# A change to a kernel

A Trainium2 kernel in Tile. Each change is traced through the code before it is run; then its result is given, and at the end why.

## The inputs

From the reference program:

~~~python
D_MODEL = 2048
BATCH = 1
SEQ = 256
DEPTH = 1
POOL_WIDTH = D_MODEL // 2
POOL_WINDOWS = (2, 4, 8, 16)
N_POOL_GROUPS = len(POOL_WINDOWS)
POOL_GROUP = POOL_WIDTH // N_POOL_GROUPS
N_Q_HEADS = 16
N_KV_HEADS = 4
GROUP = N_Q_HEADS // N_KV_HEADS
HEAD_DIM = D_MODEL // N_Q_HEADS
NSA_WIDTH = N_Q_HEADS * HEAD_DIM
KV_WIDTH = N_KV_HEADS * HEAD_DIM
CMP_BLOCK = 32
CMP_STRIDE = 16
CMP_HIDDEN = 2 * HEAD_DIM
SEL_BLOCK = 64
N_SEL = 16
WINDOW = 512
Q_BLOCK = 128
ROPE_THETA = 10000.0
EPS = 1e-6
NEG = -1e30
FORCE = 1e6
N_BRANCHES = 2
IN_SPLITS = (POOL_WIDTH, POOL_WIDTH, NSA_WIDTH, KV_WIDTH, KV_WIDTH, KV_WIDTH, KV_WIDTH,
             KV_WIDTH, KV_WIDTH, NSA_WIDTH, 3 * N_Q_HEADS)
D_IN = sum(IN_SPLITS)
CHUNK = 64
N_MEM = 256
N_BRANCH = 3
D_CONV = D_MODEL // 2
CONV_WIDTH = 31
ATTN_HEAD_DIM = 64
D_ATTN = D_MODEL // 2
N_ATTN_HEADS = D_ATTN // ATTN_HEAD_DIM
LEFT_CHUNKS = 8
BAND = LEFT_CHUNKS + 1
MAX_REL = 256
N_MEM_HEADS = 4
D_MEM = D_MODEL // 2
def setup_inputs(seed=0):
    out = dict(first_inputs(seed))
    for name, value in second_inputs(seed + 1).items():
        if name != "x":
            out[name + "_2"] = value
    return out
def setup_inputs(seed=0):
    import zlib
    import numpy as np
    out = dict(_drawn_inputs(seed))
    spreads = {}
    factors = {'cmp_pe_k': 8.0,
     'cmp_w1_k': 2.922,
     'cmp_w2_k': 2.794,
     'cmp_pe_v': 6.514,
     'b_merge': 8.0,
     'mem_norm_g_2': 8.0,
     'gate_b_2': 4.125,
     'conv_b_2': 14.578,
     'conv_ln_b_2': 29.385,
     'rel_bias_2': 25.253,
     'ffn_conv_b_2': 11.954,
     'conv_ln_g_2': 8.0,
     'ffn_norm_g_2': 4.615}
    for name, (base, spread) in spreads.items():
        noise = np.random.default_rng([zlib.crc32(name.encode()), seed]).standard_normal(out[name].shape)
        drawn = base * np.exp(spread * noise) if base else spread * noise
        out[name] = __import__('jax').numpy.asarray(drawn.astype(out[name].dtype))
    for name, factor in factors.items():
        out[name] = (out[name] * factor).astype(out[name].dtype)
    return out
~~~

## The kernel

This version passes the check below. Parts that the changes do not touch are left out, as marked.

~~~python
from collections import deque
import numpy as np
import concourse.bass as bass
import concourse.tile as tile
from concourse import mybir
from concourse._compat import with_exitstack
F32 = mybir.dt.float32
F32R = mybir.dt.float32r
AF = mybir.ActivationFunctionType
ALU = mybir.AluOpType
AX = mybir.AxisListType
D, T, EPS, NEG = 2048, 256, 1e-6, -1e30
KT = D // 128
DFF = 5632
FF_A, FF_B = 24, 20
NSA_SCALE = 128 ** -0.5
MEM_SCALE = 256 ** -0.5
POOL_LEAD = 4
GATE_LEAD = 4
QM_AT = (0, 0, 2, 4)
PARAMS = [("norm_w", 16), ("pool_scale", 8), ("b_merge", 32), ("final_norm_w", 16),
          ("mix_norm_g_2", 16), ("mem_norm_g_2", 16), ("gate_b_2", 48), ("conv_w_2", 248),
          ("conv_b_2", 8), ("conv_ln_g_2", 8), ("conv_ln_b_2", 8), ("ffn_norm_g_2", 16),
          ("ffn_conv_w_2", 264), ("ffn_conv_b_2", 88), ("final_norm_g_2", 16),
          ("cmp_pe_k", 32), ("cmp_pe_v", 32)]
CONSTS = [("ident", 128), ("ones", 128), ("cm", 256), ("kcm", 32), ("rowv", 2), ("cos", 256),
          ("sin", 256), ("kcos", 16), ("ksin", 16), ("pinv", 64)]
def _offsets(spec):
    o, r = 0, {}
    for n, w in spec:
        r[n] = (o, o + w)
        o += w
    return r, o
POFF, NPAR = _offsets(PARAMS)
COFF, NCON = _offsets(CONSTS)
class Strip:
    def __init__(self, grans, act, epi, mode="ws", pre=None):
        self.grans, self.act, self.epi, self.mode, self.pre = grans, act, epi, mode, pre
        self.nkt, self.end = sum(n for _, n in grans), None
class Builder:
    RAW, HL, NR, NF, OWN, AHEAD, RUN, LIMIT, FILL, TAPS, WARM = 3, 4, 21, 28, 8, 2, 6, 1000, -600, 2, 4
    def __init__(self, ctx, tc, ins, out):
        self.tc, self.nc, self.i, self.out = tc, tc.nc, ins, out
        pool = lambda name, bufs, **k: ctx.enter_context(tc.tile_pool(name=name, bufs=bufs, **k))
        self.one = pool("one", 1)
        self.tmp = pool("tmp", 2)
        self.ps = pool("ps", 2, space=bass.MemoryType.PSUM)
        self.dr = pool("dr", 1, space=bass.MemoryType.DRAM)
        ctx.enter_context(tc.manual_schedule())
        self.rfree = deque(self.one.tile([128, 2, 512], F32R, name=f"R{i}") for i in range(self.NR))
        self.ffree = deque(self.one.tile([128, 2, 256], F32, name=f"F{i}") for i in range(self.NF))
        self.shared = {
            "A": deque(self.ps.tile([128, 512], F32, name=f"A{i}", bufs=1) for i in range(3)),
            "ps": deque(self.ps.tile([128, 2, 512], F32, name=f"ps{i}", bufs=1) for i in range(2)),
            "O": deque([self.ps.tile([128, 512], F32, name="O", bufs=1)])}
        self.epis, self.run, self.bg, self.fill = [], [], deque(), deque()
        self.cur, self.held, self.acc = None, {}, []
        self.spent = dict(pe=0, dve=0, act=0)
        self.behind = dict(dve=0, act=0)
        self.step, self.next_turn = 0, 0
        self.n = 0
    def rp(self):
        while not self.rfree:
            yield
        return self.rfree.popleft()
    def rps(self, n):
        while len(self.rfree) < n:
            yield
        return [self.rfree.popleft() for _ in range(n)]
    def fp(self):
        while len(self.ffree) <= self.OWN:
            yield
        return self.ffree.popleft()
    def detach(self, page):
        h = self.held[id(self.cur)]
        self.held[id(self.cur)] = [x for x in h if x is not page]
        return page
    def keep(self):
        while not self.ffree:
            yield
        return self.ffree.popleft()
    def own(self):
        while not self.ffree:
            yield
        p = self.ffree.popleft()
        self.held.setdefault(id(self.cur), []).append(p)
        return p
    def free(self, *pages):
        for p in pages:
            h = self.held.get(id(self.cur), [])
            if any(p is x for x in h):
                self.held[id(self.cur)] = [x for x in h if x is not p]
            (self.rfree if p.dtype == F32R else self.ffree).append(p)
    def t(self, tag, shape, bufs=2, dt=F32):
        self.n += 1
        return self.tmp.tile(shape, dt, tag=tag, name=f"{tag}_{self.n}", bufs=bufs)
    def get(self, kind):
        while not self.shared[kind]:
            yield
        return self.shared[kind].popleft()
    def put(self, kind, *tiles):
        self.shared[kind].extend(tiles)
    def cost(self, engine, ap, per, fixed):
        n = 1
        for d in ap.shape[1:]:
            n *= d
        self.spent[engine] += n * per + fixed
    def act(self, out, in_, f=AF.Copy, **k):
        self.cost("act", out, 0.83, 90 + 90 * sum(not isinstance(k.get(x, 0.0), float) for x in ("scale", "bias")))
        return self.nc.scalar.activation(out, in_, f, **k)
    def tt(self, out, a, b, op):
        self.cost("dve", out, 1.04, 130)
        return self.nc.vector.tensor_tensor(out, a, b, op=op)
    def mul(self, out, a, b):
        return self.tt(out, a, b, ALU.mult)
    def add(self, out, a, b):
        return self.tt(out, a, b, ALU.add)
    def stt(self, out, a, s, b, op0, op1):
        self.cost("dve", out, 1.04, 130)
        return self.nc.vector.scalar_tensor_tensor(out, a, s, b, op0=op0, op1=op1)
    def ts(self, out, a, s1, s2=None, op0=ALU.mult, op1=None):
        self.cost("dve", out, 0.52, 130)
        if op1 is None:
            return self.nc.vector.tensor_scalar(out, a, s1, None, op0=op0)
        return self.nc.vector.tensor_scalar(out, a, s1, s2, op0=op0, op1=op1)
    def addmax(self, out, a, b, mx):
        self.cost("dve", out, 1.04, 130)
        return self.nc.vector.tensor_tensor_reduce(out, a, b, scale=1.0, scalar=-3e38, op0=ALU.add,
                                                   op1=ALU.max, accum_out=mx)
    def reduce(self, out, a, op):
        self.cost("dve", a, 1.04, 70)
        return self.nc.vector.tensor_reduce(out, a, AX.X, op)
    def recip(self, out, a):
        self.cost("dve", out, 8.3, 60)
        return self.nc.vector.reciprocal(out, a)
    def mm(self, out, l, r, start, stop):
        self.cost("pe", out, 0.42 if r.dtype == F32R and r.shape[-1] * len(r.shape) >= 256 else 1.67, 0)
        return self.nc.tensor.matmul(out, l, r, start=start, stop=stop, skip_group_check=True)
    def mm3(self, out, lh, ll, rh, rl, start=True, stop=True):
        self.mm(out, lh, rl, start, False)
        self.mm(out, ll, rh, False, False)
        self.mm(out, lh, rh, False, stop)
    def tr(self, out, in_, n=128):
        self.cost("pe", out, 1.67, 0)
        return self.nc.tensor.transpose(out, in_, self.ident[0:n, 0:n])
    def split(self, hi, lo, src, scale=None):
        if scale is None:
            self.act(hi, src)
            self.tt(lo, src, hi, ALU.subtract)
        else:
            self.act(hi, src, scale=scale)
            self.stt(lo, src, scale, hi, ALU.mult, ALU.subtract)
    def splitp(self, page, src, scale=None):
        self.split(page[:, :, 0:256], page[:, :, 256:512], src, scale)
    def splitg(self, page, src, gains):
        for f in range(2):
            self.act(page[:, f, 0:256], src[:, f, :], scale=gains[:, f:f + 1])
        for f in range(2):
            self.stt(page[:, f, 256:512], src[:, f, :], gains[:, f:f + 1], page[:, f, 0:256], ALU.mult, ALU.subtract)
    def bc2(self, ap):
        return ap[:, None, :].to_broadcast([128, 2, 256])
    def par(self, n, a=0, b=None):
        o, e = POFF[n]
        return self.params[:, o + a:(e if b is None else o + b)]
    def con(self, n, p=128):
        o, e = COFF[n]
        return self.consts[0:p, o:e]
    def dma(self, out, in_):
        return self.nc.sync.dma_start(out, in_)
    def job(self, g):
        self.epis.append(g)
    def room(self, limit=None):
        limit = self.LIMIT if limit is None else limit
        return all(self.behind[e] + self.spent[e] - self.spent["pe"] < limit for e in self.behind)
    def advance(self, g):
        self.cur = g
        try:
            next(g)
            return True
        except StopIteration:
            self.free(*self.held.pop(id(g), []))
            return False
        finally:
            self.cur = None
    def round(self, force=0):
        self.step += 1
        self.epis = [g for g in self.epis if self.advance(g)]
        run, self.run, ok = self.run, [], True
        for g in run:
            ok = force or ok and self.room()
            if not ok or self.advance(g):
                self.run.append(g)
        if self.bg and len(self.run) < self.RUN and (force or self.room()):
            g = self.bg.popleft()
            if self.advance(g):
                self.run.append(g)
        for _ in range(self.TAPS):
            if not self.fill or not (force == 2 or self.room(self.FILL)):
                break
            self.fill = deque(g for g in list(self.fill)[:2] if self.advance(g)) + deque(list(self.fill)[2:])
        for e in self.behind:
            self.behind[e] = max(0, self.behind[e] + self.spent[e] - self.spent["pe"])
        self.spent = dict.fromkeys(self.spent, 0)
    def drain(self, cond):
        n = 0
        while not cond():
            self.round(2 if n > 8 or not (self.run or self.bg) else 1)
            n += 1
            assert n < 501, "a job waits for ever"
    def turn(self, gap=2):
        while self.step < self.next_turn:
            yield
        self.next_turn = self.step + gap
    def stream(self, strips):
        steps, grans = [], []
        def granules(ss):
            for s in ss:
                kt = 0
                for ap, n in s.grans:
                    yield s, ap, n, kt
                    kt += n
        def order():
            for s in strips:
                if isinstance(s, Strip):
                    yield from granules([s])
                else:
                    runs = [granules(x) for x in s[:2]]
                    for i in s[2]:
                        yield next(runs[i])
        for s, ap, n, kt in order():
            for k0 in range(0, n, 4):
                m = min(4, n - k0)
                steps.append((s, len(grans), k0, m, kt + k0, k0 + m >= n))
            grans.append((ap, n))
        raw, hl, loaded, done = {}, {}, 0, 0
        def load(most):
            nonlocal loaded
            while loaded < min(len(grans), most) and loaded - done < self.RAW:
                ap, n = grans[loaded]
                r = raw[loaded] = self.t("raw", [128, 8, 256], self.RAW)
                if loaded:
                    self.dma(r[:, 0:n, :], ap)
                else:
                    self.dma(r[:, 0:4, :], ap[:, 0:4, :])
                    self.dma(r[:, 4:8, :], ap[:, 4:8, :])
                loaded += 1
        def split(j):
            nonlocal done
            s, g, k0, m, _, end = steps[j]
            h = self.t("hi", [128, 4, 256], self.HL, F32R)
            l = self.t("lo", [128, 4, 256], self.HL, F32R)
            if j % 6 == 5:
                self.act(h[:, 0:m, :], raw[g][:, k0:k0 + m, :])
                self.nc.gpsimd.tensor_tensor(l[:, 0:m, :], raw[g][:, k0:k0 + m, :], h[:, 0:m, :], op=ALU.subtract)
            else:
                self.split(h[:, 0:m, :], l[:, 0:m, :], raw[g][:, k0:k0 + m, :])
            hl[j] = h, l
            if end:
                del raw[g]
                done = g + 1
        for j in range(self.RAW):
            self.start_loads(j)
            load(j + 1)
        self.start_loads(self.RAW)
        for j in range(self.AHEAD):
            self.round()
            split(j)
        ended = None
        for j, (s, g, k0, m, kt, _) in enumerate(steps):
            if j + self.AHEAD < len(steps):
                split(j + self.AHEAD)
                load(len(grans))
            if kt == 0:
                self.drain(lambda: self.shared["ps"])
                s.ps = self.shared["ps"].popleft()
                if s.pre:
                    self.job(s.pre())
            self.drain(lambda: all(s.act(kt + q) is not None for q in range(m)))
            h, l = hl.pop(j)
            ps = s.ps
            for q in range(m):
                k = kt + q
                first, last = k == 0, k == s.nkt - 1
                x = s.act(k)
                if s.mode == "ws":
                    for f in range(2):
                        c = slice(f * 128, f * 128 + 128)
                        if last:
                            self.mm(ps[:, f, 0:256], l[:, q, c], x[:, 0:256], False, False)
                        self.mm(ps[:, f, :], h[:, q, c], x, first, last)
                        if not last:
                            self.mm(ps[:, f, 0:256], l[:, q, c], x[:, 0:256], False, False)
                elif s.mode == "as":
                    for f in range(2):
                        c = f * 128
                        self.mm(ps[:, f, 0:256], x[:, c:c + 128], h[:, q, :], first, False)
                        self.mm(ps[:, f, 0:256], x[:, c:c + 128], l[:, q, :], False, False)
                        self.mm(ps[:, f, 0:256], x[:, 256 + c:384 + c], h[:, q, :], False, last)
                else:
                    if last:
                        self.mm(ps[0:60, 0, 0:256], x[:, 0:60], l[:, q, :], False, False)
                    self.mm(ps[0:120, 0, 0:256], x, h[:, q, :], first, last)
                    if not last:
                        self.mm(ps[0:60, 0, 0:256], x[:, 0:60], l[:, q, :], False, False)
            if ended is not None:
                self.job(ended)
                ended = None
            self.round()
            if kt + m == s.nkt:
                ended = s.epi(ps)
                if s.end:
                    s.end()
        self.job(ended)
        self.drain(lambda: not (self.epis or self.run or self.bg or self.fill))
    def sum2(self, ps):
        t = yield from self.own()
        self.act(t, ps[:, :, 256:512])
        y = yield from self.own()
        self.add(y, ps[:, :, 0:256], t)
        self.free(t)
        self.put("ps", ps)
        return y
    def accsq(self, acc, first, src, gains=None):
        if first:
            q = acc
        else:
            q = yield from self.own()
        if gains is None:
            self.act(q, src, AF.Square)
        else:
            for f in range(2):
                self.act(q[:, f, :], src[:, f, :], AF.Square, scale=gains[:, f:f + 1])
        if not first:
            self.add(acc, acc, q)
            self.free(q)
    def sums(self, acc):
        p = yield from self.get("A")
        for i in range(2):
            for f in range(2):
                self.mm(p[:, i:i + 1], acc[:, f, i * 128:i * 128 + 128], self.ones[:, 0:1], f == 0, f == 1)
        self.free(acc)
        if any(acc is a for a in self.acc):
            self.acc = []
        return p
    def rstd(self, r, p, n, mid=None):
        v, q = self.t("nv", [128, 2], 1), self.t("nq", [128, 2], 1)
        if mid is not None:
            self.mul(q, p[:, 0:2], mid)
            self.mul(q, q, mid)
        self.ts(v, p[:, 0:2] if mid is None else q, 1.0 / n, EPS, ALU.mult, ALU.add)
        self.put("A", p)
        self.newton(r, q, v)
    def newton(self, r, q, v):
        self.act(q, v, AF.Sqrt)
        self.recip(r, q)
        self.mul(q, r, r)
        self.mul(q, q, v)
        self.ts(q, q, -0.5, 1.5, ALU.mult, ALU.add)
        self.mul(r, r, q)
    def spread(self, r, pause=True):
        dp = yield from self.own()
        d = dp[:, 0, :]
        for i in range(2):
            self.ts(d[:, i * 128:i * 128 + 128], self.ident, r[:, i:i + 1])
        p = yield from self.get("A")
        if pause:
            yield
        self.mm(p[:, 0:256], self.ones, d, True, True)
        self.free(dp)
        return p
    def rr(self, r):
        t = yield from self.keep()
        p = yield from self.spread(r)
        self.act(t[:, 0, :], p[:, 0:256])
        self.act(t[:, 1, :], p[:, 0:256], scale=0.5)
        self.put("A", p)
        return t
    def setup(self):
        nc = self.nc
        self.params = self.one.tile([128, NPAR], F32, name="params")
        self.consts = self.one.tile([128, NCON], F32, name="consts")
        self.small = self.one.tile([128, 124], F32, name="small")
        self.ident, self.ones = self.con("ident"), self.con("ones")
        a, b = POFF["mem_norm_g_2"]
        nc.scalar.dma_start(self.params[:, a:b], self.i["params"][:, a:b])
        P, A = self.ffree[-1].rearrange("p a b -> p (a b)"), self.shared["A"][0]
        nc.vector.memset(P, 0.0)
        nc.scalar.activation(self.small[:, 0:2], P[:, 0:2], AF.Copy)
        for _ in range(self.WARM):
            self.nc.tensor.matmul(A, P[:, 0:128], P, start=True, stop=True)
        nc.scalar.dma_start(self.params[:, 0:a], self.i["params"][:, 0:a])
        nc.scalar.dma_start(self.params[:, b:], self.i["params"][:, b:])
    def start_loads(self, j):
        if j < 3:
            for p in ((0, 1), (2, 3), (4, 5, 6, 7))[j]:
                self.dma(self.mem_pages[p], self.i["memT"][p])
        else:
            self.dma(self.consts, self.i["consts"])
    def mem_start(self):
        self.memS = [None] * 8
        self.rm = None
        self.mem_pages = pages = [self.ffree.popleft() for _ in range(8)]
        def g():
            for p in range(8):
                r = self.rfree.popleft()
                self.splitg(r, pages[p], self.par("mem_norm_g_2", 2 * p, 2 * p + 2))
                self.memS[p] = r
                if p % 2:
                    yield
            acc = yield from self.fp()
            for p in range(8):
                yield from self.accsq(acc, p == 0, pages[p])
                self.free(pages[p])
                yield
            p = yield from self.sums(acc)
            yield
            rm = self.small[:, 114:116]
            self.rstd(rm, p, D)
            yield
            self.rrm = yield from self.rr(rm)
            self.rm = rm
        self.job(g())
    def x_start(self):
        self.S1 = [None] * 8
        def g():
            wg = [(yield from self.fp()), (yield from self.fp())]
            for a in range(2):
                v = wg[a].rearrange("p a b -> p (a b)")[:, 0:384].rearrange("p (k n) -> p k n", k=8)
                self.dma(v, self.i["w_br"][a])
                wg[a] = (wg[a], v)
            yield
            for a in range(2):
                self.mul(wg[a][1], wg[a][1],
                         self.par("norm_w", 8 * a, 8 * a + 8)[:, :, None].to_broadcast([128, 8, 48]))
            acc = yield from self.fp()
            pg, tk = None, None
            xs = {}
            for p in range(9):
                if p < 8:
                    xs[p] = yield from self.fp()
                    self.dma(xs[p], self.i["xT"][p])
                    yield
                if p:
                    x = xs.pop(p - 1)
                    r = yield from self.rp()
                    self.splitg(r, x, self.par("norm_w", 2 * p - 2, 2 * p))
                    yield from self.accsq(acc, p == 1, x)
                    if pg is None:
                        pg = yield from self.get("O")
                    for f in range(2):
                        k = 2 * (p - 1) + f
                        for i in range(2):
                            self.mm(pg[:, i * 48:i * 48 + 48], x[:, f, i * 128:i * 128 + 128],
                                    wg[k // 8][1][:, k % 8, :], k == 0 and i == 0, k == 15)
# ... lines 455 to 470 left out
            G = self.gates = self.small[:, 2:98].rearrange("p (i n) -> p i n", i=2)
            for i in range(2):
                self.act(G[:, i, :], pg[:, i * 48:i * 48 + 48], AF.Tanh, scale=rh[:, i:i + 1])
            self.put("O", pg)
            yield
# ... lines 476 to 486 left out
    def kact(self, pages):
        return lambda k: None if pages[k // 2] is None else pages[k // 2][:, k % 2, :]
    def mem_strips(self):
        self.kd = [self.dr.tile([128, 2, 256], F32, name=f"kd{h}") for h in range(4)]
        self.vd = [self.dr.tile([128, 2, 256], F32, name=f"vd{h}") for h in range(4)]
        def kepi(h):
            def g(ps):
                y = yield from self.sum2(ps)
                while self.rm is None:
                    yield
                yield
                self.mul(y, y, self.bc2(self.rrm[:, 0, :]))
                yield
                self.dma(self.kd[h], y)
            return g
        def vepi(h):
            def g(ps):
                y = yield from self.own()
                for i in range(2):
                    self.act(y[:, i, :], ps[:, i, 0:256], scale=self.rm[:, i:i + 1])
                self.put("ps", ps)
                yield
                self.dma(self.vd[h], y)
                if h == 3:
                    self.free(*self.memS)
            return g
# ... lines 513 to 516 left out
    def block1_strips(self):
# ... lines 518 to 520 left out
        def strip(epi, mode="ws", act=s1, pre=None):
            j = pos[0]
            pos[0] += 1
            return Strip([(w[j, g], 8) for g in range(2)], act, epi, mode, pre)
        out = []
        self.kb = {}
# ... lines 527 to 555 left out
        def cmp_act(which):
            def a(k):
                if self.kb.get((which, 0), 0) < 2:
                    return None
                pg = self.kb[which][k // 8]
                c = (k % 8) * 120
                return pg.rearrange("p a b -> p (a b)")[:, c:c + 120]
            return a
        self.cmp_ready = 0
        def cmp_epi(which):
            def g(ps):
# ... lines 567 to 579 left out
                z = a[:, 0:128].rearrange("p (f n) -> p f n", f=2)[:, :, 0:60]
                self.act(th, z, AF.Tanh, scale=0.5)
                self.stt(th, th, 1.0, z, ALU.add, ALU.mult)
                self.act(hT[:, :, 0:60], th, scale=0.5)
                self.put("A", a)
                w2p = yield from self.fp()
# ... lines 586 to 590 left out
                if which == "k":
# ... lines 592 to 607 left out
                    self.kcS = self.one.tile([128, 4, 2, 16], F32R, name="kcS")
# ... lines 609 to 628 left out
        def rope(ps, dst):
# ... lines 630 to 642 left out
            for f in range(2):
                self.tt(dst(f)[1], z[:, f, :], dst(f)[0], ALU.subtract)
        def k_epi(br, j):
            def g(ps):
                if br == j == 0:
                    self.K = yield from self.rps(4)
                while self.K is None:
                    yield
                sl = slice(br * 256, br * 256 + 256)
                yield from rope(ps, lambda f: (self.K[2 * j + f][:, 0, sl], self.K[2 * j + f][:, 1, sl]))
            return g
# ... lines 654 to 656 left out
        def v_split(page, ps, r):
            for i in range(2):
                self.act(page[:, i, 0:256], ps[:, i, 0:256], scale=r[:, i:i + 1])
            for i in range(2):
                self.stt(page[:, i, 256:512], ps[:, i, 0:256], r[:, i:i + 1], page[:, i, 0:256], ALU.mult, ALU.subtract)
            self.put("ps", ps)
        self.v_split = v_split
        def v_epi(br, j):
            def g(ps):
                page = yield from self.rp()
                v_split(page, ps, self.r1)
                self.V[br][j] = page
                yield
            return g
# ... lines 671 to 673 left out
        def q_epi(s):
            def g(ps):
                page = yield from self.rp()
                yield from rope(ps, lambda f: (page[:, f, 0:256], page[:, f, 256:512]))
                self.Q[s] = page
            return g
        def sg_epi(s):
            def g(ps):
                y = yield from self.sum2(ps)
                yield
                self.mul(y, y, self.bc2(self.rr1[:, 1, :]))
                yield
                page = yield from self.fp()
                self.act(page, y, AF.Tanh)
                yield
                self.stt(page, page, 1.0, y, ALU.add, ALU.mult)
                self.SG[s] = page
                self.bg.extend(self.nsa_jobs(s))
# ... lines 692 to 696 left out
        def pool_epi(c):
            gr, half = c // 2, c % 2
            def g(ps):
# ... lines 700 to 728 left out
                m, win = gt, 2 << gr
                self.stt(m, a[:, 16:272], 1.0 / win, u, ALU.mult, ALU.subtract)
                self.mul(a[:, 0:16], a[:, 16:32], self.con("pinv")[:, gr * 16:gr * 16 + 16])
                self.tt(m[:, 0:16], a[:, 0:16], u[:, 0:16], ALU.subtract)
                yield
                pg = self.PL[gr]
# ... lines 735 to 737 left out
        def mix_act(gr):
            return lambda k: (None if self.PL[gr] is None or self.PL[gr][1] < 2
                              else self.PL[gr][0][:, k, :])
# ... lines 741 to 755 left out
        def mix(gr):
            return Strip([(self.i["w_mix"][gr], 2)], mix_act(gr), mix_epi(gr))
# ... lines 758 to 763 left out
        def gate_epi(s, c, name, rr, key):
            def g(ps):
                y = yield from self.sum2(ps)
                yield
                self.mul(y, y, self.bc2(rr()[:, 1, :]))
                yield
                for f in range(2):
                    b = c + 2 * s + f
                    self.act(y[:, f, :], y[:, f, :], AF.Tanh, bias=self.par(name, b, b + 1))
                self.GT[key, s] = self.detach(y)
            return g
# ... lines 775 to 808 left out
        def kgran(w, s, n=2):
            return [(w[s, g], 8) for g in range(n)]
# ... lines 811 to 827 left out
        self.x1d = [self.dr.tile([128, 2, 256], F32, name=f"x1d{s}") for s in range(8)]
# ... lines 829 to 831 left out
        def wo_pre(s):
            def f():
                if s == 0:
                    self.acc = [(yield from self.fp()), (yield from self.fp())]
                xr[s] = yield from self.fp()
                self.dma(xr[s], self.i["xT"][s])
            return f
# ... lines 839 to 879 left out
    def nsa_jobs(self, s):
# ... lines 881 to 883 left out
        K = lambda hl: self.K[g][:, hl, :].rearrange("p (b k) -> p b k", b=2)
        gates = self.gates.rearrange("p i (h b) -> p i h b", b=3)[:, :, 2 * s:2 * s + 2, :]
        def kc():
# ... lines 887 to 896 left out
            P = self.t("pk", [128, 2, 2, 16], 3)
# ... lines 898 to 904 left out
            self.reduce(mx, P3, ALU.max)
            self.tt(P3, P3, mx[:, :, None].to_broadcast([128, 4, 16]), ALU.subtract)
            yield
            self.act(P3, P3, AF.Exp, scale=NSA_SCALE)
            yield
            self.reduce(mx, P3, ALU.add)
# ... lines 911 to 928 left out
        def unit(qt, h):
# ... lines 930 to 936 left out
            P = Pp.rearrange("p a b -> p (a b)")
# ... lines 938 to 945 left out
            for b in range(2):
                self.act(P[:, b * w:b * w + w], P[:, b * w:b * w + w], AF.Exp, scale=NSA_SCALE,
                         bias=mx[:, b:b + 1], accum_out=sm[:, b:b + 1])
            yield
# ... lines 950 to 954 left out
        def pv(qt, blocks):
# ... lines 956 to 961 left out
            for i, (b, kb) in enumerate(blocks):
                for h in range(2):
                    u = (i * 2 + h) * 128
                    k0 = b * w + kb * 128
                    self.tr(a[:, u:u + 128], Pt[qt, h][0][:, k0:k0 + 128])
            st["t", qt] = st.get(("t", qt), 0) + 1
            if st["t", qt] == 1 + qt:
# ... lines 969 to 975 left out
            O = st["O"]
            for i, (b, kb) in enumerate(blocks):
                V = self.V[b][g // 2]
# ... lines 979 to 1000 left out
        def osplit(i):
            while len(self.rfree) < (6 if not self.nsa_done else 3 if self.YP[3] is None else 1):
                yield
            page = yield from self.rp()
            self.splitp(page, self.SG[i])
            self.OS[i] = page
            yield
            self.free(self.SG[i])
        return [kc(), unit(0, 0), unit(0, 1), unit(1, 0), unit(1, 1),
                pv(0, [(0, 0), (1, 0)]), pv(1, [(0, 0), (0, 1)]), pv(1, [(1, 0), (1, 1)])]
    def block2_strips(self):
# ... lines 1012 to 1015 left out
        def strip(epi, mode="ws", act=s2, pre=None):
            j = pos[0]
            pos[0] += 1
            return Strip(kgran(w, j), act, epi, mode, pre)
# ... lines 1020 to 1022 left out
        def qk_epi(gi, d, r):
            def g(ps):
                y = yield from self.sum2(ps)
                while self.rr2 is None:
                    yield
                yield
                self.mul(y, y, self.bc2(r()))
                yield
                page = yield from self.rp()
                self.splitp(page, y)
                d[gi] = page
            return g
        def cv_epi(gi):
            def g(ps):
                page = yield from self.rp()
                self.v_split(page, ps, self.rb)
                self.CV[gi] = page
                self.AS[gi] = None
                self.bg.extend(self.chunk_jobs(gi))
                yield
            return g
        self.CC, self.conv_done, self.CS = [None] * 4, 0, [None] * 4
        def uc_epi(c):
            def g(ps):
# ... lines 1047 to 1062 left out
                wc = self.par("conv_w_2", c * 31, c * 31 + 31)
                self.act(acc, glu[:, 30:286], AF.Identity, scale=wc[:, 30:31],
                         bias=self.par("conv_b_2", c, c + 1))
                self.fill.append(taps(page, glu, acc, wc))
            return g
        def taps(page, glu, acc, wc):
            for j in range(30):
                self.stt(acc, glu[:, j:j + 256], wc[:, j:j + 1], acc, ALU.mult, ALU.add)
                yield
            self.free(page)
            self.conv_done += 1
            if self.conv_done == 8:
                self.job(self.ln_job())
# ... lines 1076 to 1083 left out
        def as_done():
            self.free(*self.AS)
            self.as_done = True
        self.as_done = False
        self.QM, self.MEMS = {}, [None] * 4
        def qm_epi(h):
            g0 = qk_epi(h, self.QM, lambda: self.rr2[:, 0, :])
            def g(ps):
                yield from g0(ps)
                self.bg.extend(self.mem_jobs(h))
            return g
# ... lines 1095 to 1115 left out
        def wo_pre(s):
            def f():
                if s == 0:
                    self.acc = [(yield from self.fp())]
                hr[s] = yield from self.fp()
                self.dma(hr[s], self.x1d[s])
            return f
# ... lines 1123 to 1155 left out
        def up_epi(j):
            def g(ps):
# ... lines 1158 to 1165 left out
                for f in (1, 0):
                    self.act(z[:, f, :], y[:, f, :], AF.Identity, scale=cw[f][:, 2:3], bias=cb[f])
                yield
                for f in (1, 0):
# ... lines 1170 to 1187 left out
            return g
        def ff_act(k0):
            def a(k):
                k += k0
                return self.FA[k // 2][:, k % 2, :] if self.FA.get((k // 2, k % 2)) else None
            return a
        def sums(a, f, start=False, stop=False):
            for i in range(2):
                self.mm(self.ss[i][:, 0:1], a[:, f, i * 128:i * 128 + 128], self.ones[:, 0:1], start, stop)
        def down_epi(part, s):
            def g(ps):
# ... lines 1199 to 1206 left out
                if s < 7:
# ... lines 1208 to 1214 left out
                    for f in range(2):
                        self.act(h[:, f, :], h[:, f, :], scale=gain[:, f:f + 1])
                    if s == 6:
                        yield
# ... lines 1219 to 1235 left out
                R = (yield from self.spread(r, False))[:, 0:256]
# ... lines 1237 to 1243 left out
        def acc_pre():
            self.acc = [(yield from self.fp())]
# ... lines 1246 to 1255 left out
    def chunk_jobs(self, gi):
        jobs = []
        def pair(ft):
            p = 2 * gi + ft
            Pt, st = {}, {}
            def head(h):
# ... lines 1262 to 1273 left out
                TB = st["TB"]
                self.nc.vector.memset(TB[0:64, h, 192:256], NEG)
                Pp = yield from self.keep()
                P = Pp.rearrange("p a b -> p (a b)")
# ... lines 1278 to 1294 left out
            def pv(kb):
# ... lines 1296 to 1317 left out
                O = st["O"]
                V = self.CV[gi]
# ... lines 1320 to 1332 left out
                for rows, o in half:
                    self.tt(page[rows, ft, 256:512], o, page[rows, ft, 0:256], ALU.subtract)
                self.put("O", O)
                if ft == 1:
# ... lines 1337 to 1342 left out
    def mem_jobs(self, h):
# ... lines 1344 to 1358 left out
        def score():
            while "k" not in st:
                yield
            Q, K = self.QM[h], st["k"]
# ... lines 1363 to 1371 left out
            P = Pp.rearrange("p a b -> p (a b)")
# ... lines 1373 to 1377 left out
            for qt in range(2):
                c = slice(qt * 256, qt * 256 + 256)
                self.act(P[:, c], a[:, c], AF.Exp, scale=MEM_SCALE, bias=mx[:, qt:qt + 1],
                         accum_out=sm[:, qt:qt + 1])
            self.put("A", a)
# ... lines 1383 to 1388 left out
        def pv():
# ... lines 1390 to 1409 left out
            O = yield from self.get("O")
            V = st["v"]
# ... lines 1412 to 1425 left out
    def ln_job(self):
        C = self.CC
# ... lines 1428 to 1438 left out
        mu = (yield from self.own())[:, 0, :]
        self.act(mu, p[:, 0:256], scale=1.0 / 1024)
        self.put("A", p)
        yield
        for i in range(4):
            self.tt(C[i], C[i], self.bc2(mu), ALU.subtract)
            yield
            yield from self.accsq(acc, i == 0, C[i])
# ... lines 1447 to 1454 left out
        for i in range(4):
# ... lines 1456 to 1458 left out
            for f in range(2):
                j = 2 * i + f
                self.act(c[:, f, :], c[:, f, :], AF.Identity, scale=self.par("conv_ln_g_2", j, j + 1),
                         bias=self.par("conv_ln_b_2", j, j + 1))
            t = yield from self.own()
# ... lines 1464 to 1473 left out
    def build(self):
        self.setup()
        self.x_start()
        self.mem_start()
        strips = self.mem_strips() + self.block1_strips() + self.block2_strips()
        self.stream(strips)
@with_exitstack
def kernel_body(ctx, tc, ins, out):
    Builder(ctx, tc, ins, out).build()
def _strips(w, cols):
    K = w.shape[0]
    out = np.empty((len(cols), K // 128, 128, 256), w.dtype)
    v = w.reshape(K // 128, 128, -1)
    for s, cs in enumerate(cols):
        o = 0
        for a, b in cs:
            out[s, :, :, o:o + b - a] = v[:, :, a:b]
            o += b - a
    return out
def _gran(t, n=8):
    s, k = t.shape[:2]
    return np.ascontiguousarray(t.reshape(s, k // n, n, 128, 256).transpose(0, 1, 3, 2, 4))
def _seq(a, n, step=256):
    return [[(a + step * i, a + step * i + 256)] for i in range(n)]
def _pair(a, b, n):
    return [[(a + 128 * i, a + 128 * i + 128), (b + 128 * i, b + 128 * i + 128)] for i in range(n)]
def _fm(v):
    return np.ascontiguousarray(v.reshape(-1, 128).T)
def _tokens(x):
    return np.ascontiguousarray(x.T.reshape(8, 2, 128, 256).transpose(0, 2, 1, 3))
def _constants():
    c = np.zeros((128, NCON), np.float32)
    def put(n, v):
        c[:, COFF[n][0]:COFF[n][0] + v.shape[1]] = v
# ... lines 1508 to 1522 left out
    def tab(pos):
        a = (pos.astype(np.float32)[None, :] * inv[:, None]).astype(np.float64)
        return np.cos(a), np.sin(a) * sign
# ... lines 1526 to 1532 left out
    put("pinv", np.tile(np.concatenate(pinv)[None, :], (128, 1)))
# ... lines 1534 to 1590 left out
def kernel(**inputs):
# ... lines 1592 to 1595 left out
    for name, a in _layout(inputs).items():
        arrays[f"in_{name}"] = a
        ins[name] = nc.dram_tensor(f"in_{name}", a.shape, mybir.dt.from_np(a.dtype), kind="ExternalInput").ap()
    out = nc.dram_tensor("out_0", (8, 128, 2, 256), F32, kind="ExternalOutput").ap()
# ... lines 1600 to 1605 left out
~~~

## The check

Each version is built for the chip and then run in the instruction-level simulator with its race detector on. The run must end, and the outputs must be finite and agree with the reference within bounds. A version can fail by a data race, a semaphore race, a deadlock, NaN or inf, wrong values, a read of memory that it has not written, or a refusal by the build. The simulator fills memory that was never written with NaN and refuses most reads of bytes that still belong to an earlier tile. Tile gives a tile its slot at its first write; tiles of one tag take their slots in the order in which the code first writes them, while other ready work may be reordered; a deadlock over slots is found when the kernel is built. The race detector takes semaphore waits and drains, with what follows from them, as order. Queue order serves between TensorE's matmuls and transposes, except in the row-tile case below; on another engine it does not order a compute instruction's write after an earlier compute instruction's read, whatever the distance. It also counts as data races, when nothing orders them, two engines on one PSUM bank and 32-partition quadrant, reads included; two matmuls from different row tiles of one tiling mode into one bank and quadrant; and two Pool instructions in which different Q7 cores both read or both write the same 16 partitions, the cores being counted from each operand's start partition. A wait on an engine's compute instruction covers its earlier compute instructions. Most reads of SBUF or PSUM bytes last written under another tensor's name are refused, padding included.

## Change 1, to the kernel above

~~~diff
--- before.py
+++ after.py
@@ -38,7 +38,7 @@
         self.grans, self.act, self.epi, self.mode, self.pre = grans, act, epi, mode, pre
         self.nkt, self.end = sum(n for _, n in grans), None
 class Builder:
-    RAW, HL, NR, NF, OWN, AHEAD, RUN, LIMIT, FILL, TAPS, WARM = 3, 4, 21, 28, 8, 2, 6, 1000, -600, 2, 4
+    RAW, HL, NR, NF, OWN, AHEAD, RUN, LIMIT, FILL, TAPS, WARM = 3, 4, 21, 28, 8, 3, 6, 1000, -600, 2, 4
     def __init__(self, ctx, tc, ins, out):
         self.tc, self.nc, self.i, self.out = tc, tc.nc, ins, out
         pool = lambda name, bufs, **k: ctx.enter_context(tc.tile_pool(name=name, bufs=bufs, **k))
@@ -251,7 +251,8 @@
             l = self.t("lo", [128, 4, 256], self.HL, F32R)
             if j % 6 == 5:
                 self.act(h[:, 0:m, :], raw[g][:, k0:k0 + m, :])
-                self.nc.gpsimd.tensor_tensor(l[:, 0:m, :], raw[g][:, k0:k0 + m, :], h[:, 0:m, :], op=ALU.subtract)
+                self.act(l[:, 0:m, :], raw[g][:, k0:k0 + m, :], scale=-1.0)
+                self.nc.gpsimd.dma_start(l[:, 0:m, :], raw[g][:, k0:k0 + m, :], accum_op=ALU.add)
             else:
                 self.split(h[:, 0:m, :], l[:, 0:m, :], raw[g][:, k0:k0 + m, :])
             hl[j] = h, l
~~~

### Trace

1. The hunks.
 - Constants: AHEAD goes from 2 to 3. HL stays 4 and RAW stays 3, so tags "hi", "lo" and "raw" keep their slot counts.
 - `split(j)` for j % 6 == 5: the Pool `tensor_tensor` becomes a ScalarE write of `l` with scale -1.0, then a `gpsimd.dma_start` from `raw` into `l` with `accum_op=ALU.add`. The operands are `[128, m, 256]`, F32 source and F32R destination.

2. Does AHEAD = 3 overfill four hi/lo slots? The prologue splits steps 0, 1, 2 into slots 0, 1, 2. Trip j=0 runs `split(3)` into slot 3, then the matmuls of step 0. Trip j=1 runs `split(4)`, which needs slot 0. Its last readers are step 0's matmuls, already written in the program. A middle trip j=100 holds steps 100 to 103, which is four, and step 103 takes the slot of step 99, whose matmuls came a trip earlier. The last three trips fail `j + self.AHEAD < len(steps)` and only consume. The writer waits only on earlier instructions, so no cycle forms.

3. Can `raw[g]` be missing in `split`? Three granules are loaded before the prologue. The first granules have 8 tiles, so steps 0 and 1 are granule 0 and step 2 is granule 1; both are present. In the main loop `load(len(grans))` follows each split and restores `loaded - done` to 3. A one-step granule, such as `w_mix` with n=2, raises `done` by one and is followed by a load. The next split's granule is therefore always loaded.

4. Can a raw slot be refilled under the new DMA's read? The DMA is issued inside `split` before `done = g + 1`, and the refill of that slot is written later. Both go through tile operands, so the later load waits on the DMA's completion. This is a longer wait than before, but it points backwards in program order.

5. Are the two writes of `l` ordered? `self.act(l[:, 0:m, :], ..., scale=-1.0)` writes exactly the range that the DMA updates, under the same tile name. The DMA's write of `l` conflicts with that earlier write, so the dependency tracking places a wait before it. The Trainium skill's DMA page warns that an accumulate reads its destination and writes later with nothing holding the bytes. No other instruction touches them between: the matmuls reading `l` are written later and depend on the DMA. Every element is named once, so there are no duplicate destinations.

6. Are the values right? First `h` = round(raw) by ScalarE. Then `l` = round(-raw), which is -h if rounding is symmetric in sign, as round-to-nearest is. Adding raw gives raw - h, the residual that the former subtraction gave. A final cast to F32R only rounds the small residual. For m=2 only half of the tile is written, and the matmuls read only `q in range(m)`.

7. Is the DMA legal on its engine? The Trainium skill's DMA page ties accumulation to the GpSimd queue and also ties casts to it, saying that a float32r destination always casts. The transfer is issued from `nc.gpsimd`, so both needs are met on that queue. Whether both may be combined the Trainium skill does not say. Both ends are SBUF, no PSUM is touched, and dim 0 is 128 partitions. Each partition row is m*1024 bytes, 4 KiB at m=4, so the descriptor count is small.

8. Does the shifted job schedule matter? The prologue runs one more `round()`, and `self.act` adds about 940 ns to `spent["act"]` on every sixth step. `room` may delay optional jobs. `drain` calls `round(1)` and then `round(2)`, which bypass `room`, so a delayed job still advances. Page ownership in the left-out jobs is partly unseen; the printed `own`, `keep` and `fp` loops poll and do not block. In the three prologue rounds `mem_start` splits pages whose loads `start_loads(0..2)` issued earlier, so those reads have writers.

9. Weighing. The slot counts close at exactly four, the raw window closes, and the accumulate is ordered on both sides. The riskiest new access is the accumulating F32-to-F32R DMA into `l`; its issue from `self.nc.gpsimd.dma_start` is the line that meets both queue rules. A builder refusal of that combination remains possible but nothing printed establishes it. The forecast is a pass.

Verdict before the run: it passes the check (chance of passing: 64 in 100).

### Result

The version passed the check. It also gave the right result on a Trainium2 chip.

## Why change 1 passed

A near version was refused by the build:

~~~text
ValueError: Not enough space for pool "tmp" with 65.84375 kb per partition, max_allocated=0 in MemoryType.SB. There was 58.90625 kb per partition left
  Pool allocated at kernel.py:44
  line 1602, in kernel: kernel_body(tc, ins, out)
~~~

From that version to this one:

~~~diff
--- before.py
+++ after.py
@@ -39,5 +39,5 @@
         self.nkt, self.end = sum(n for _, n in grans), None
 class Builder:
-    RAW, HL, NR, NF, OWN, AHEAD, RUN, LIMIT, FILL, TAPS, WARM = 3, 5, 21, 28, 8, 3, 6, 1000, -600, 2, 4
+    RAW, HL, NR, NF, OWN, AHEAD, RUN, LIMIT, FILL, TAPS, WARM = 3, 4, 21, 28, 8, 3, 6, 1000, -600, 2, 4
     def __init__(self, ctx, tc, ins, out):
         self.tc, self.nc, self.i, self.out = tc, tc.nc, ins, out
~~~

Two places could have broken. The first is the slot count. With AHEAD at 3, trip j runs `split(j + self.AHEAD)` while steps j to j+2 still wait for their matmuls, so four hi and four lo tiles are live, exactly HL = 4. Step j+3 takes the slot of step j-1, whose matmuls are already written, so every wait points back (code).

A fifth slot does not fit. The near version's HL is 5 and its "tmp" needs 65.84375 KiB, with 58.90625 left (message). One `[128, 4, 256]` F32R tile is 4 KiB per partition, so one more slot of hi and lo costs 8 KiB. With HL at 4, "tmp" is 57.84375 KiB, which leaves 1.0625 KiB. The deciding rule is the build's space check.

The second is the accumulate. The Trainium skill's page on DMA warns that nothing holds the destination bytes between its read and its write. Here `self.act(l[:, 0:m, :], ..., scale=-1.0)` comes first, the matmuls reading `l` come later, and Tile makes the waits. The page puts casting and accumulating on the GpSimd queue, and `self.nc.gpsimd.dma_start` uses it.

The trace in hindsight. The forecast was right. Step 2 decided the slot question: four live tiles against HL = 4, recounted as correct. Steps 5 to 7 closed the order, values and queue of the new DMA. Step 7 left open whether one DMA may both cast to F32R and accumulate; the build, the simulator and the chip run settle that this one works. Step 8 rested partly on left-out jobs, and the finished run settles their progress. The space margin of 1.0625 KiB was not formed; HL and the tile shapes did not change, so the sum did not grow.

To carry over. When a software lookahead grows over a rotating tag, count the tiles live at the deepest point against the slots. If slots are added instead, add their bytes for every tag that shares the constant and compare with the room left.
